# A change to a kernel

A Trainium2 kernel in raw Bass. Each change is traced through the code before it is run; then its result is given, and at the end why.

## The inputs

From the reference program:

~~~python
D_MODEL = 1024
BATCH = 1
SEQ = 128
DEPTH = 4
DEC_BATCH = 1
DEC_SEQ = 128
PAST_LEN = 128
GRID_W = 64
N_MIXERS = 4
N_HYENA = (DEPTH + 3) // 4
N_GLA = (DEPTH + 2) // 4
N_FNET = (DEPTH + 1) // 4
N_POOL = DEPTH // 4
HY_ORDER = 2
HY_BANDS = 8
HY_EMB = 1 + 2 * HY_BANDS
HY_FILTER_HIDDEN = 64
HY_FAST_DECAY = 0.3
HY_SLOW_DECAY = 1.5
HY_DECAY_TARGET = 1e-2
GLA_HEADS = 4
GLA_DK = D_MODEL // 2 // GLA_HEADS
GLA_DV = D_MODEL // GLA_HEADS
GLA_GATE_RANK = 16
GLA_GATE_NORMALIZER = 16.0
GLA_CHUNK = 64
FNET_GROUPS = 4
POOL_WINDOWS = (2, 4, 8, 16)
POOL_GROUP = D_MODEL // len(POOL_WINDOWS)
MOE_GROUPS = 4
MOE_PER_GROUP = 4
MOE_EXPERTS = MOE_GROUPS * MOE_PER_GROUP
MOE_HIDDEN = D_MODEL // 2
NORM_EPS = 1e-6
kernel_name = 'hybrid_diffusion_trunk_step'
~~~

The reference program's inputs, by name, type and shape:

~~~text
x_prompt: float32 [1, 128, 1024]
x_sample: float32 [1, 128, 1024]
state_gla: float32 [1, 1, 2, 4, 128, 256]
c: float32 [1, 1024]
c_ctx: float32 [1024]
w_ada: float32 [4, 1024, 6144]
b_ada: float32 [4, 6144]
norm_g: float32 [4, 2, 1024]
hy_w_in: float32 [1, 1024, 3072]
hy_b_in: float32 [1, 3072]
hy_conv_w: float32 [1, 3, 3072]
hy_conv_b: float32 [1, 3072]
hy_f_w1: float32 [1, 17, 64]
hy_f_b1: float32 [1, 64]
hy_f_freq: float32 [1, 64]
hy_f_w2: float32 [1, 64, 64]
hy_f_b2: float32 [1, 64]
hy_f_w3: float32 [1, 64, 4096]
hy_skip: float32 [1, 2, 1024]
hy_w_out: float32 [1, 1024, 1024]
hy_b_out: float32 [1, 1024]
gla_w_q: float32 [1, 1024, 512]
gla_w_k: float32 [1, 1024, 512]
gla_w_v: float32 [1, 1024, 1024]
gla_w_g: float32 [1, 1024, 1024]
gla_w_gk1: float32 [1, 2, 1024, 16]
gla_w_gk2: float32 [1, 2, 16, 512]
gla_b_gk: float32 [1, 2, 512]
gla_norm_g: float32 [1, 256]
gla_w_o: float32 [1, 1024, 1024]
fn_w_out: float32 [1, 1024, 1024]
fn_b_out: float32 [1, 1024]
pool_w: float32 [1, 4, 256, 256]
pool_b: float32 [1, 1024]
pool_scale: float32 [1, 1024]
moe_w_rg: float32 [4, 1024, 4]
moe_w_re: float32 [4, 1024, 16]
moe_w1: float32 [4, 16, 1024, 512]
moe_w3: float32 [4, 16, 1024, 512]
moe_w2: float32 [4, 16, 512, 1024]
final_g: float32 [1024]
~~~

## The kernel

This version passes the check below. Parts that the changes do not touch are left out, as marked.

~~~python
import math
from contextlib import ExitStack
import numpy as np
import concourse.bass as bass
from concourse import mybir
F32 = mybir.dt.float32
BF16 = mybir.dt.bfloat16
F32R = mybir.dt.float32r
I32 = mybir.dt.int32
U8 = mybir.dt.uint8
ALU = mybir.AluOpType
ACT = mybir.ActivationFunctionType
AX = mybir.AxisListType
D = 1024
L = 128
G = 2
NT = G * L
# ... lines 18 to 24 left out
HEADS, DK, DV, CH = 4, 128, 256, 64
# ... lines 26 to 58 left out
    inv_re[0] /= 2
    inv_im = -2 * sin.T / (2 * L)
    inv_im[0] = nyq / (2 * L)
    dft = np.concatenate([fwd_re, fwd_im, k_im, k_d, inv_re, inv_im], axis=1)
    bands = np.linspace(1e-4, HY_BANDS - 1, HY_BANDS)
    a = (2 * np.pi * n / L)[:, None] * bands[None]
    pos = np.concatenate([(n / L)[:, None], np.cos(a), -np.sin(a)], axis=-1).T
    deltas = np.linspace(math.log(1e-2) / 1.5, math.log(1e-2) / 0.3, D)
    window = np.exp(-np.linspace(0, 1, L)[:, None] * np.abs(deltas)[None])
    c = D // 4
    ch = 2 * np.pi * np.outer(np.arange(c), np.arange(c)) / c
    cs = np.concatenate([np.cos(ch), np.sin(ch)], axis=1).reshape(2, P, 2 * c).transpose(1, 0, 2).reshape(P, -1)
    tok = 2 * np.pi * np.outer(n, n) / L
    fnet = np.concatenate([cs, np.cos(tok) / math.sqrt(L * c), -np.sin(tok) / math.sqrt(L * c)], axis=1)
    def mean(length, k):
        m = np.zeros((length, length))
        for t in range(length):
            lo, hi = max(t - k // 2, 0), min(t + k - k // 2, length)
            m[t, lo:hi] = 1.0 / (hi - lo)
        return m
    pool = []
    for g in range(G):
        for k in WINDOWS:
            m = mean(L, k) if g == 0 else np.kron(mean(L // GRID_W, k), mean(GRID_W, k))
            pool.append((m - np.eye(L)).T)
    pool = np.concatenate(pool, axis=1)
    base = np.concatenate([np.eye(P), np.tile(np.arange(SLOTS), (P, 1)),
                           np.tile(np.arange(4, 0, -1), (P, 1))], axis=1)
    s, t = np.arange(P)[:, None] % CH, np.arange(P)[None]
    same = (np.arange(P)[:, None] // CH) == (t // CH)
    mask = np.concatenate([same & (s <= t % CH), same & (s >= t % CH)], axis=1)
    out = {"base": base, "upper": np.triu(np.ones((P, P)), 1), "dft": dft, "pos": pos, "window": window,
           "fnet": fnet, "pool": pool, "mask": mask}
    return {k: v.astype(np.float32) for k, v in out.items()}
def piece_stream():
    def ada(n, lo=0, hi=KD):
# ... lines 95 to 104 stand in the diff
        experts = [("moe", i, p, kind, q) for p in range(PAIRS) for kind in range(3) for q in range(SLABS)
                   if p or kind < 2]
        for what in before[i] + [("first", i)] + experts + [("further", i)]:
            if what[0] in ("first", "further"):
                out.append((what, None, None))
                continue
            out.append((what, at % RING, at // RING))
            at += 1
    return out
def build(nc, a):
    stream = piece_stream()
    where = {what: (slot, nth) for what, slot, nth in stream}
    ctx = ExitStack()
    sems = {}
    def s(name):
        if name not in sems:
            sems[name] = ctx.enter_context(nc.semaphore(name))
        return sems[name]
    def sb(name, shape, dt=F32):
        return ctx.enter_context(nc.sbuf_tensor(name, shape, dt))
    with ctx:
        ring = [sb(f"ring{i}", [P, SLAB]) for i in range(RING)]
        xT = sb("xT", [P, KD, G, L])
        hT = sb("hT", [P, KD, G, L])
        arena_at = nc.sbuf_base
        arena = sb("arena", [P, 20480])
        cm = sb("cm", [P, 1280])
        base = sb("base", [P, 196])
        ident, iota, tie = base[:, 0:128], base[:, 128:192], base[:, 192:196]
        ones = sb("ones", [P, P])
        ones16, upper16 = sb("ones16", [P, P], BF16), sb("upper16", [P, P], BF16)
        zeros = sb("zeros", [P, P], BF16)
        vec = sb("vec", [P, VECS])
        mod = sb("mod", [P, LAYERS, 48, G])
        scale = sb("scale", [P, LAYERS, 2, KD, G])
        condT = sb("condT", [P, KD, 32])
# ... lines 141 to 147 left out
        bank = [ctx.enter_context(nc.psum_tensor(f"bank{i}", [P, 512], F32)) for i in range(8)]
# ... lines 149 to 173 left out
        uT = ar(6144, 24, G, L)
# ... lines 175 to 203 left out
                    for i in range(LAYERS)]
        yb = ar(14336, 4, NT)
        fnp = ar(8192, G, 4, 512)
        fnm = ar(12288, KD, G, L)
        plr = ar(8192, G, 4, 256)
        qT, kT = ar(0, HEADS, G, L), ar(1024, HEADS, G, L)
        vrow = ar(2048, G, D)
        gT = ar(4096, KD, NT)
        gx, gt = ar(6144, 1024), ar(7168, 1024)
        e1, e2 = ar(8192, 1024), ar(9216, 1024)
        qe, ke, kdT = ar(10240, HEADS, G, L), ar(11264, HEADS, G, L), ar(12288, HEADS, G, L)
        reset = ar(11264, 1024)
        kdr = ar(13312, G, HEADS, P)
        sc = ar(14336, G, HEADS, P)
        s1c, s1l, s2 = ar(15360, HEADS, DV), ar(16384, HEADS, DV), ar(17408, HEADS, DV)
        s0 = ar(18432, 2, HEADS, DV)
        oT, osq, ors = ar(8192, KD, G, L), ar(10240, KD, NT), ar(6144, HEADS, NT)
        wg1 = cm[:, 0:256].rearrange("p (k r) -> p k r", k=KD)
        gk1 = cm[:, 0:NT]
        wg2 = cm[:, 256:1280].rearrange("p (d n) -> p d n", d=2)
        def psum_tok(b, n):
            return bank[b][:, 0:n * P].rearrange("p (a b) -> p a b", a=n)
        def rtv(lo, *dims):
            n = int(np.prod(dims))
            v = rt[:, lo:lo + n]
            if len(dims) == 1:
                return v
            names = "abcd"[:len(dims)]
            return v.rearrange(f"p ({' '.join(names)}) -> p {' '.join(names)}", **dict(zip(names, dims)))
        r_gd, r_ge = rtv(0, G, 4), rtv(8, G, 4)
        r_dd, r_de = rtv(16, G), rtv(18, G)
        r_gm, r_key, r_km, r_og = rtv(20, G), rtv(24, G, 4), rtv(32, G), rtv(40, G, 4)
        r_x4 = rtv(48, G, 4, 4)
        r_le, r_m1, r_o1, r_o2 = rtv(80, G, 4), rtv(88, G), rtv(96, G, 4), rtv(104, G, 4)
        r_le2, r_m2, r_sg, r_w1, r_w2 = rtv(112, G, 4), rtv(120, G), rtv(122, G), rtv(124, G), rtv(126, G)
        r_wt, r_mt, r_rk = rtv(128, G, 4), rtv(136, G, 4), rtv(144, G, EXPERTS)
# ... lines 240 to 246 stand in the diff
            if k == "ada":
                return "ada_mm", KD * what[1] + what[2] + 1
            if k == "w_in":
                return "win_mm", 2 * what[1] + 2
            if k in ("w_out", "wo", "fn"):
                return "res_mm", KD * {"w_out": 0, "wo": 1, "fn": 2}[k] + 2 * what[1] + 2
            if k == "pool":
                return "mix_mm", 16
            if k == "moe":
                return USED[what[3]], primed(SLABS * (PAIRS * what[1] + what[2]) + what[4] + 1)
            c = what[1]
            return "gla_proj", {"wq": 1 + c, "wk": 3 + c, "wv": 5 + 2 * (c // 2) + c % 2, "wg": 10 + 2 * c}[k]
        def source(what):
            k, c = what[:2]
            if k == "ada":
                return a["w_ada"][KD * c + what[2]]
            if k == "pool":
                return a["pool_w"][0]
            name = {"w_in": "hy_w_in", "w_out": "hy_w_out", "wo": "gla_w_o", "fn": "fn_w_out", "wq": "gla_w_q",
                    "wk": "gla_w_k", "wv": "gla_w_v", "wg": "gla_w_g"}[k]
            return a[name][c]
        USED = ["h1_mm", "h3_mm", "y_mm"]
        def expert_slab(n):
            return a["moe_w"][bass.ds(n, 1)].rearrange("o p n -> p (o n)")
        def prime(eng, *names):
            for pre in ("", "fb_"):
                for name in names:
                    eng.sem_inc(s(pre + name), 1)
        def primed(count):
            return count + 1
        def needed_rounds(eng, i):
            eng.wait_ge(s("rounds_known"), i + 1)
            return eng.value_load(over[0:1, 0:1], min_val=1, max_val=NT // SLOTS)
        def fb_count(eng, name):
            reg = eng.alloc_register(name)
# ... lines 282 to 307 left out
        def _(sp):
# ... lines 309 to 319 left out
            for what, slot, nth in stream:
# ... lines 321 to 333 left out
                if what[0] == "further":
                    i = what[1]
                    rounds = needed_rounds(sp, i)
                    def one_round(b):
                        for kind in range(3):
                            sp.wait_ge(s(USED[kind]), primed(SLABS * PAIRS * (i + 1)))
                        with sp.Fori(0, COUPLES) as c:
                            for j in range(2):
                                for kind in range(3):
                                    sp.wait_ge(s("fb_" + USED[kind]), primed(SLABS * (2 * (b + c) + j)))
                                    for q in range(SLABS):
                                        sp.dma_start(ring[where["moe", i, 1, kind, q][0]][:],
# ... lines 346 to 355 left out
                if what[0] == "moe":
# ... lines 357 to 369 left out
        def pe_gla(pe, arrived, ada, ada_turned, norm, h_ready, project, residual):
            ada(5, 0, 3)
            norm(2)
            ada(5, 3, 5)
# ... lines 374 to 376 left out
                last = mm(bank[4][0:32, 0:NT], wg1[:, k, :], hT[:, k].rearrange("p g t -> p (g t)"),
                          start=k == 0, stop=k == KD - 1)
            last.then_inc(s("gk1_mm"), 1)
            for w, name in enumerate(("wq", "wk")):
                for h in range(HEADS):
                    if h % 2 == 0:
                        w8 = arrived((name, h // 2), KD)
                    for k in range(KD):
                        last = mm(half(4 * w + h), w8[:, k, (h % 2) * P:(h % 2) * P + P],
                                  hT[:, k].rearrange("p g t -> p (g t)"), start=k == 0, stop=k == KD - 1)
                    if h % 2:
                        last.then_inc(s("gla_proj"), 1)
                if w == 0:
                    ada(5, 5, 8)
                    gates(pe, 0)
                    ada_turned(5)
            for c in range(4):
                w8 = arrived(("wv", c), KD)
                for g in range(G):
                    b = 2 * (c // 2) + g
                    if c % 2 == 0:
                        pe.wait_ge(s("qk_ready"), 1 + b)
                    for k in range(KD):
                        last = mm(bank[b][:, 256 * (c % 2):256 * (c % 2) + 256], hT[:, k, g], w8[:, k, :],
                                  start=k == 0, stop=k == KD - 1)
                    if c % 2:
                        last.then_inc(s("gla_proj"), 1)
            gates(pe, 1)
            pe.wait_ge(s("v_ready"), 4)
            for m in range(4):
                mm(bank[m][:], zeros[:], zeros[:, 0:1].broadcast_to([P, 512]), start=True, stop=False,
                   skip_group_check=True)
            def g_tiles(first, end):
                pe.wait_ge(s("mod_ready"), 6)
                for m in range(first, end):
                    if m == 3:
# ... lines 413 to 418 stand in the diff
                for g in range(G):
                    if g or d:
                        pe.wait_ge(s("kdr_ready"), 2 * d + g)
                    for h in range(HEADS):
                        last = tr(bank[6][:, h * P:h * P + P], kdT[:, h, g], ident)
                    last.then_inc(s("kd_tr"), 1)
            g_tiles(0, 1)
            for d in range(2):
                pe.wait_ge(s("qke_ready"), 2 * d + 2)
                pe.wait_ge(s("upd_read"), 3 * d) if d else pe.wait_ge(s("gate_x"), 2)
                for g in range(G):
                    for h in range(HEADS):
                        last = mm(bank[4 + g][:, h * P:h * P + P], ke[:, h, g], qe[:, h, g])
                    last.then_inc(s("scores_mm"), 1)
                if d == 0:
                    k_rows(0)
                    g_tiles(1, 2)
                else:
                    g_tiles(7, 8)
                for g in range(G):
                    pe.wait_ge(s("sc_ready"), 2 * d + g + 1)
                    for m in range(KD):
                        last = mm(half(m)[:, g * L:g * L + L], vrow[:, g, m * P:m * P + P], sc[:, g, m // 2, :],
                                  start=False, stop=False, skip_group_check=True)
                last.then_inc(s("intra_mm"), 1)
                pe.wait_ge(s("kdr_ready"), 2 * d + 2)
                pe.wait_ge(s("s0_loaded"), 32)
                steps = (((1, d), (1, d, s0[:, d])), ((0, d), (1, 1 - d, s1l)), ((0, 1 - d), (0, 1 - d, s1c)))
                for n, ((g, c), (gi, ci, st)) in enumerate(steps):
                    if n:
                        pe.wait_ge(s("upd_read"), 3 * d + n)
                    for h in range(HEADS):
                        last = mm(bank[4 + h // 2][:, (h % 2) * DV:(h % 2) * DV + DV],
                                  kdr[c * CH:c * CH + CH, g, h, :], vrow[c * CH:c * CH + CH, g, h * DV:h * DV + DV])
                    last.then_inc(s("upd_mm"), 1)
                    for m in range(KD):
                        last = mm(half(m)[:, gi * L + ci * CH:gi * L + ci * CH + CH],
                                  st[:, m // 2, (m % 2) * P:(m % 2) * P + P], qe[:, m // 2, gi, ci * CH:ci * CH + CH],
                                  start=False, stop=False, skip_group_check=True)
                last.then_inc(s("o_mm"), 1)
                if d == 0:
# ... lines 460 to 467 stand in the diff
                dst = bank[4 + h // 2][:, (h % 2) * NT:(h % 2) * NT + NT]
                for t in range(2):
# ... lines 470 to 477 stand in the diff
            else:
                pe.wait_ge(s("gate_x"), 1)
            for h in range(HEADS):
                last = mm(bank[4 + h // 2][:, (h % 2) * NT:(h % 2) * NT + NT], wg2[0:32, d, h * P:h * P + P],
                          gk1[0:32, :])
            last.then_inc(s("gate_mm"), 1)
        @block.tensor
        def _(pe):
            reg = fb_count(pe, "pe_extra_couples")
            prime(pe, "h1_mm", "h3_mm", "hidT_mm", "selT_mm", "y_mm", "scattered")
            def arrived(what, rows):
                slot, nth = where[what]
                pe.wait_ge(s(f"full{slot}"), 16 * (nth + 1))
# ... lines 491 to 497 stand in the diff
                        last = mm(ada_bank(n)[32 * j:32 * j + 32, :], condT[:, k, :], w[:, j, :],
                                  start=k == 0, stop=k == KD - 1)
                    last.then_inc(s("ada_mm"), 1)
            def ada_turned(n):
                pe.wait_ge(s("ada_rows"), n + 1)
                for t in range(4):
                    last = tr(ada_bank(n)[:, t * P:t * P + P], rows[:, t * P:t * P + P], ident)
                last.then_inc(s("ada_tr"), 1)
            def sum_squares(n, k):
                pe.wait_ge(s("squares"), KD * n + k + 1)
                ins = mm(bank[6][:, 0:NT], ones[:], hT[:, k].rearrange("p g t -> p (g t)"),
                         start=k == 0, stop=k == KD - 1)
                if k == KD - 1:
                    ins.then_inc(s("square_sum"), 1)
            def norm(n, beside=None):
                if n:
                    pe.wait_ge(s("squares_added"), (KD - 2) * n)
                for k in (0, KD - 1) if n else range(KD):
                    sum_squares(n, k)
                    if beside is not None:
                        ada(beside, 0 if k == 0 else 1, 1 if k == 0 else 4)
            def h_ready(n, k):
                pe.wait_ge(s("h0_ready"), KD * n + k + 1)
                pe.wait_ge(s("h1_ready"), KD * n + k + 1)
            def project(dst, name, m, done, rhs=None, ready=None):
                w = arrived((name, m // 2), KD)
                for k in range(KD):
                    if ready:
                        ready(k)
                    last = mm(dst, w[:, k, (m % 2) * P:(m % 2) * P + P],
                              (hT[:, k] if rhs is None else rhs[:, k]).rearrange("p g t -> p (g t)"),
                              start=k == 0, stop=k == KD - 1)
                last.then_inc(s(done), 1)
            def residual(i, name, rhs, ready=None, turned=None, beside=None):
                for m in range(KD):
                    if m >= 4:
                        pe.wait_ge(s("y_biased"), KD * i + m - 3)
                    project(bank[m % 4][:, 0:NT], name, m, "res_mm", rhs, ready if m == 0 else None)
                    if m == 0 and turned is not None:
                        ada_turned(turned)
                norm(2 * i + 1, beside)
# ... lines 539 to 598 left out
            def moe_round(i, turned):
# ... lines 600 to 602 left out
                if turned is not None:
                    ada_turned(turned)
                for p in range(PAIRS):
# ... lines 606 to 609 left out
                    def weights(kind, q):
# ... lines 611 to 613 left out
                        return arrived(("moe", i, p, kind, q), 2)
# ... lines 615 to 626 left out
                    if more:
# ... lines 628 to 631 left out
                        if p == 0 and turned is not None:
                            pe.wait_ge(s("mod_ready"), turned + 1)
# ... lines 634 to 643 left out
            def further_round(b, i):
                pre = "fb_"
                clear_sums()
                def couple(c, last_pair):
# ... lines 648 to 654 left out
                    for j in range(2):
                        n = 2 * (b + c) + j
                        def weights(kind, q):
                            pe.wait_ge(s(f"fb_full{kind}"), 16 * SLABS * (n + 1))
                            return ring[where["moe", i, 1, kind, q][0]][:].rearrange("p (k n) -> p k n", k=2)
# ... lines 660 to 671 left out
            def moe(i, beside=None):
                pe.wait_ge(s("rw_loaded"), 32 * (i + 1))
                for k in range(KD):
                    h_ready(2 * i + 1, k)
                    last = mm(bank[4][0:20, 0:NT], rw[:, k, :], hT[:, k].rearrange("p g t -> p (g t)"),
                              start=k == 0, stop=k == KD - 1)
                last.then_inc(s("logits_mm"), 1)
                for g in range(G):
                    for k in range(KD):
                        last = tr(bank[2 * g + k // 4][:, (k % 4) * P:(k % 4) * P + P], hT[:, k, g], ident)
                    if g == 0:
                        last.then_inc(s("htok_tr"), 1)
                        pe.wait_ge(s("logits"), i + 1)
                        for gg in range(G):
                            lt = tr(bank[5][:, gg * 32:gg * 32 + 20], lraw[0:20, gg * P:gg * P + P], ident[0:20, 0:20])
                        lt.then_inc(s("logits_tr"), 1)
                last.then_inc(s("htok_tr"), 1)
                if beside is not None:
                    ada(beside, 4, 8)
                pe.wait_ge(s("members"), i + 1)
                mb = [memb[:, g, :] for g in range(G)]
                mm(bank[4][:, 0:16], upper16[:], mb[0], start=True, stop=True)
                mm(bank[4][:, 16:32], upper16[:], mb[1], start=True, stop=False)
                mm(bank[4][:, 16:32], ones16[:], mb[0], start=False, stop=True)
                mm(bank[4][:, 32:48], ones16[:], mb[0], start=True, stop=False)
                mm(bank[4][:, 32:48], ones16[:], mb[1], start=False, stop=True).then_inc(s("ranks_mm"), 1)
                pe.wait_ge(s("htok_rest"), 4 * (i + 1))
                moe_round(i, beside)
                rounds = needed_rounds(pe, i)
                def one_round(b):
                    pe.wait_ge(s("x_added"), KD * (2 * i + 2))
                    pe.wait_ge(s("fb_rounds_added"), primed(b // COUPLES))
                    further_round(b, i)
                further_rounds(pe, i, rounds, reg, one_round)
# ... lines 706 to 747 left out
            ada(0, 0, 8)
            ada_turned(0)
            pe.wait_ge(s("spec_ready"), 12)
            for m in range(24):
                if m >= 4:
                    pe.wait_ge(s("up_ready"), m - 3)
                project(bank[m % 4][:, 0:NT], "w_in", m, "win_mm",
                        ready=(lambda k: h_ready(0, k)) if m == 0 else None)
            pe.wait_ge(s("up_ready"), 24)
            def to_rows(n):
# ... lines 758 to 763 left out
                for k in range(KD):
                    last = tr(bank[4 + k // 4][:, (k % 4) * P:(k % 4) * P + P], uT[:, k, n % G], ident)
# ... lines 766 to 769 left out
                    pe.wait_ge(s("prods"), 4 * n)
                for w, f in enumerate((FRE, FIM)):
                    for h in range(2):
                        last = mm(bank[2 * w + h][:], f, zt[:, n % G, h * 512:h * 512 + 512])
                last.then_inc(s("zf_mm"), 1)
            def inverse(n):
                pe.wait_ge(s("yspec"), 2 * n + 2)
                pe.wait_ge(s("zt_ready"), min(2 * n + 4, 8))
                if n:
                    pe.wait_ge(s("z_ready"), n)
                for k in range(KD):
                    dst = bank[4 + k // 4][:, (k % 4) * P:(k % 4) * P + P]
                    mm(dst, ysp[:, 0, k * P:k * P + P], IRE, start=True, stop=False)
                    last = mm(dst, ysp[:, 1, k * P:k * P + P], IIM, start=False, stop=True)
                last.then_inc(s("zi_mm"), 1)
            to_rows(0)
            ada(1, 0, 1)
            forward(0)
            to_rows(1)
            ada(1, 1, 5)
            forward(1)
            inverse(0)
            ada(1, 5, 8)
            ada(2, 0, 3)
            to_rows(2)
            ada_turned(1)
            ada(2, 3, 4)
            forward(2)
            inverse(1)
            ada(2, 4, 8)
            ada(3, 0, 2)
            to_rows(3)
            ada_turned(2)
            ada(3, 2, 3)
            forward(3)
            inverse(2)
# ... lines 806 to 816 stand in the diff
            pe.wait_ge(s("cm_loaded"), 16 * 5)
            cg, cl, sl = cm[:, 0:1024].rearrange("p (k n) -> p k n", k=2), cm[:, 1024:1152], cm[:, 1152:1280]
            for g in range(G):
                for r in range(4):
                    n = 4 * g + r
                    if n >= 4:
                        pe.wait_ge(s("mix_rows"), n - 3)
                    for k in range(2):
                        if g == 0:
                            h_ready(4, 2 * r + k)
                        last = mm(bank[n % 4][:], hT[:, 2 * r + k, g], cg[:, k, :], start=k == 0, stop=k == 1)
                    last.then_inc(s("mix_mm"), 1)
# ... lines 829 to 834 stand in the diff
                    mm(dst, rws[:, (m % 2) * P:(m % 2) * P + P], cl, start=True, stop=False)
# ... lines 836 to 845 stand in the diff
            pw = arrived(("pool", 0), KD)
            pe.wait_ge(s("cm_loaded"), 16 * 6)
            for g in range(G):
                for r in range(4):
                    n = 4 * g + r
                    dst = bank[n // 2][:, (n % 2) * 256:(n % 2) * 256 + 256]
                    for k in range(2):
                        if g == 0:
                            h_ready(6, 2 * r + k)
                        last = mm(dst, hT[:, 2 * r + k, g], pw[:, 2 * r + k, :], start=k == 0, stop=k == 1)
                    if r % 2:
                        last.then_inc(s("mix_mm"), 1)
            ada(10, 5, 8)
            pe.wait_ge(s("mix_rows"), 12 + 4)
            for m in range(KD):
                for g in range(G):
                    last = mm(half(m)[:, g * L:g * L + L], plr[:, g, m // 2, (m % 2) * P:(m % 2) * P + P],
                              cm[:, (4 * g + m // 2) * P:(4 * g + m // 2) * P + P])
                last.then_inc(s("res_mm"), 1)
                if m == 1:
                    ada_turned(10)
            ada(11, 0, 8)
            ada_turned(11)
            norm(7)
            moe(3)
            for g in range(G):
                for k in range(KD):
                    if g == 0:
                        pe.wait_ge(s("squares"), KD * 2 * LAYERS + k + 1)
                    last = tr(bank[4 * (1 - g) + k // 4][:, (k % 4) * P:(k % 4) * P + P], xT[:, k, g], ident)
                    if k % 4 == 3:
                        last.then_inc(s("out_tr"), 1)
                if g == 0:
                    norm(2 * LAYERS)
            pe.wait_ge(s("rstd_ready"), 2 * LAYERS + 1)
            for g in range(G):
# ... lines 882 to 884 left out
        def _(act):
# ... lines 886 to 919 left out
            def residual(i, bias, src):
                for m in range(KD):
                    act.wait_ge(s("res_mm"), KD * i + m + 1 if i < 3 else KD * i + (m | 1) + 1)
                    if m >= 4:
                        act.wait_ge(s("x_added"), KD * 2 * i + m - 3)
                    ins = dict(bias=vcol(bias, m)) if bias else {}
                    act_fn(yb[:, m % 4], src(m), ACT.Identity, **ins).then_inc(s("y_biased"), 1)
                    if m == 0:
                        load_log_exp()
                    square(2 * i + 1, m)
# ... lines 930 to 963 left out
            def moe(i):
                inverse_root(2 * i + 1)
                shift(2 * i + 1)
                act.wait_ge(s("logits_mm"), i + 1)
                act_fn(lraw[0:20, :], bank[4][0:20, 0:NT], ACT.Copy).then_inc(s("logits"), 1)
                for g in range(G):
                    act.wait_ge(s("htok_tr"), 2 * i + g + 1)
                    for h in range(2):
                        for dst in (htok_raw, htok[0]):
                            last = act_fn(dst[:, g, h * 512:h * 512 + 512], bank[2 * g + h][:], ACT.Copy)
                        last.then_inc(s("htok_big"), 1)
                    act.wait_ge(s("route_in"), 2 * i + g + 1)
                    act_fn(*route_exp[g], ACT.Exp).then_inc(s("route_exp"), 1)
                moe_round(i)
                rounds = needed_rounds(act, i)
                def one_round(b):
                    act.wait_ge(s("x_added"), KD * (2 * i + 2))
                    act.wait_ge(s("fb_rounds_added"), primed(b // COUPLES))
                    further_round(b)
                    act.wait_ge(s("fb_rounds_added"), primed(b // COUPLES + 1))
                further_rounds(act, i, rounds, reg, one_round)
# ... lines 985 to 1010 left out
            residual(0, "hy_b_out", quarter)
            moe(0)
# ... lines 1013 to 1043 left out
            def g_tiles(first, end):
                for m in range(first, end):
                    act.wait_ge(s("gla_proj"), 9 + m)
                    act_fn(gT[:, m], bank[g_bank(m)][:, 0:NT], ACT.Copy).then_inc(s("g_raw"), 1)
# ... lines 1048 to 1067 left out
            act.wait_ge(s("g_raw"), 8)
# ... lines 1069 to 1082 left out
            residual(1, None, quarter)
            moe(1)
# ... lines 1085 to 1089 left out
            for b in range(4):
                act.wait_ge(s("mix_mm"), 8 + b + 1)
                act_fn(fnm[:, 2 * b:2 * b + 2], bank[b][:].rearrange("p (h g t) -> p h g t", h=2, g=G), ACT.Copy) \
                    .then_inc(s("mix_rows"), 1)
            residual(2, "fn_b_out", quarter)
            moe(2)
# ... lines 1096 to 1101 left out
            residual(3, "pool_b", half)
            moe(3)
# ... lines 1104 to 1108 left out
        def _(dve):
# ... lines 1110 to 1119 left out
            def ada_rows(n):
                dve.wait_ge(s("ada_mm"), KD * (n + 1))
                if n:
                    dve.wait_ge(s("ada_tr"), n)
                v.tensor_copy(rows[:], ada_bank(n)[:]).then_inc(s("ada_rows"), 1)
            def ada_mod(n):
                i, q = n // 3, n % 3
                dve.wait_ge(s("ada_tr"), n + 1)
                src = ada_bank(n)[:].rearrange("p (t j r) -> p j t r", t=4, j=4)[:, :, :, 0:G]
                dst = mod[:, i, 16 * q:16 * q + 16].rearrange("p (j t) g -> p j t g", j=4)
                bia = b_ada(i, 16 * q, 16).rearrange("p (j t) -> p j t", j=4).unsqueeze(3).broadcast_to([P, 4, 4, G])
                tt(dst, src, bia, ALU.add).then_inc(s("mod_ready"), 1)
                dve.wait_ge(s("mod_ready"), n + 1)
                if q != 1:
                    w = q // 2
                    ng = vcol("norm_g", 16 * i + 8 * w, KD).unsqueeze(2).broadcast_to([P, KD, G])
                    chain(stt(scale[:, i, w], mod[:, i, 24 * w + 8:24 * w + 16], 1.0, ng, ALU.add, ALU.mult))
# ... lines 1137 to 1146 left out
            def residual(i, gate):
                for m in range(KD):
                    dve.wait_ge(s("y_biased"), KD * i + m + 1)
                    for g in range(G):
                        last = stt(xT[:, m, g], yb[:, m % 4, g * L:g * L + L], gate(m, g), xT[:, m, g],
                                   ALU.mult, ALU.add)
                    last.then_inc(s("x_added"), 1)
# ... lines 1154 to 1201 left out
            def moe_round(i, turned):
                dve.wait_ge(s("rounds_known"), i + 1)
                for p in range(PAIRS):
# ... lines 1205 to 1212 left out
                    if p == 0 and turned is not None:
                        ada_mod(turned)
# ... lines 1215 to 1237 left out
            def moe(i, beside=None):
# ... lines 1239 to 1277 left out
                if beside is not None:
                    ada_rows(beside)
                moe_round(i, beside)
# ... lines 1281 to 1346 left out
            ada_rows(0)
            ada_mod(0)
# ... lines 1349 to 1353 left out
            for m in range(24):
# ... lines 1355 to 1357 left out
                u, src = uT[:, m], up[:, m % 4]
                w = lambda t: vcol("hy_conv_w", 24 * t + m)
                chain(ts(u, src[:, :, 0:L], w(0), vcol("hy_conv_b", m), ALU.mult, ALU.add))
                chain(stt(u, src[:, :, 1:L + 1], w(1), u, ALU.mult, ALU.add))
                stt(u, src[:, :, 2:L + 2], w(2), u, ALU.mult, ALU.add).then_inc(s("conv_ready"), 1)
            def products(n):
                dve.wait_ge(s("zf_mm"), n + 1)
                for w, (ka, kb) in enumerate(((0, 1), (1, 2))):
                    if n:
                        dve.wait_ge(s("yspec"), 2 * n - 1 + w)
                    for dst, first, kk in ((prods[w][0], 0, ka), (prods[w][1], 2, kb)):
                        for h in range(2):
                            last = tt(dst[:, h * 512:h * 512 + 512], bank[first + h][:],
                                      spec[:, kk, n // 2, h * 512:h * 512 + 512], ALU.mult)
                        last.then_inc(s("prods"), 1)
            def gated(n):
                dve.wait_ge(s("zi_mm"), n + 1)
                dve.wait_ge(s("skip_ready"), n + 1)
                x_o = 8 * (n // 2 + 1)
                for h in range(2):
                    sk = vskip[n % 2].rearrange("p (k t) -> p k t", k=KD)[:, 4 * h:4 * h + 4]
                    chain(tt(sk, sk, psum_tok(4 + h, 4), ALU.add))
                    last = tt(uT[:, 4 * h:4 * h + 4, n % G], sk, uT[:, x_o + 4 * h:x_o + 4 * h + 4, n % G], ALU.mult)
                last.then_inc(s("z_ready"), 1)
            dve.wait_ge(s("conv_ready"), 24)
            products(0)
            products(1)
            gated(0)
            ada_rows(1)
            ada_mod(1)
            products(2)
            gated(1)
            ada_rows(2)
            ada_mod(2)
            products(3)
            gated(2)
# ... lines 1394 to 1401 stand in the diff
            fl = lambda x: x.rearrange("p h g t -> p (h g t)")
            def cumulate(d):
                if d:
                    dve.wait_ge(s("scores_mm"), 2)
                chain(v.memset(reset[:], 1.0))
                e = reset.rearrange("p (n t) -> p n t", t=CH)
                v.memset(e[:, :, 0:1] if d == 0 else e[:, :, CH - 1:CH], 0.0)
                dve.wait_ge(s("gate_ln"), d + 1)
                chain(stt(gx[:], gx[:], 0.0, gt[:], ALU.min, ALU.subtract))
                if d == 0:
                    v.tensor_tensor_scan(gt[:], reset[:], gx[:], 0.0, ALU.mult, ALU.add).then_inc(s("gate_cum"), 1)
                else:
                    v.tensor_tensor_scan(gt[:, ::-1], reset[:, ::-1], gx[:, ::-1], 0.0, ALU.mult, ALU.add) \
                        .then_inc(s("gate_cum"), 1)
                dve.wait_ge(s("gate_cum"), 2 * d + 1)
                b16 = gt.rearrange("p (n t) -> p n t", t=CH)
                bl = b16[:, :, CH - 1:CH] if d == 0 else b16[:, :, 0:1]
                tt(gx.rearrange("p (n t) -> p n t", t=CH), bl.broadcast_to([P, 16, CH]), b16, ALU.subtract) \
                    .then_inc(s("gate_cum"), 1)
            def keys(d):
                dve.wait_ge(s("qk_ready"), 4)
                dve.wait_ge(s("k_exp"), 2 * d + 1)
                tt(fl(ke), fl(kT), e2[:], ALU.mult).then_inc(s("qke_ready"), 1)
                dve.wait_ge(s("k_exp"), 2 * d + 2)
                if d:
                    dve.wait_ge(s("kd_tr"), 2)
                tt(fl(kdT), fl(kT), gx[:], ALU.mult).then_inc(s("kd_ready"), 1)
            def queries(d):
                dve.wait_ge(s("q_exp"), d + 1)
                if d:
                    dve.wait_ge(s("o_mm"), 1)
                tt(fl(qe), fl(qT), e1[:], ALU.mult).then_inc(s("qke_ready"), 1)
            def scores(d):
                dve.wait_ge(s("sc_clear"), 1)
                if d:
                    dve.wait_ge(s("intra_mm"), 1)
                for g in range(G):
                    dve.wait_ge(s("scores_mm"), 2 * d + g + 1)
                    if d:
                        v.memset(sc[:, g], 0.0).then_inc(s("sc_clear"), 1)
                        dve.wait_ge(s("sc_clear"), 2 + g)
                    v.copy_predicated(sc[:, g], mask[:, d, :].unsqueeze(1).broadcast_to([P, HEADS, P]),
                                      psum_tok(4 + g, 4)).then_inc(s("sc_ready"), 1)
            e4 = e1.rearrange("p (h g t) -> p h g t", h=HEADS, g=G)
            pu = lambda h: bank[4 + h // 2][:, (h % 2) * DV:(h % 2) * DV + DV]
            def states(d):
                dec = lambda h, g, c: e4[:, h, g, c * CH + CH - 1:c * CH + CH] if d == 0 else \
                    e4[:, h, g, c * CH:c * CH + 1]
                dve.wait_ge(s("s0_loaded"), 32)
                if d == 1:
                    dve.wait_ge(s("state_stored"), 16)
                    dve.wait_ge(s("o_mm"), 1)
                dve.wait_ge(s("upd_mm"), 3 * d + 1)
                for h in range(HEADS):
                    last = stt(s1l[:, h], s0[:, d, h], dec(h, 1, d), pu(h), ALU.mult, ALU.add)
                last.then_inc(s("upd_read"), 1)
                dve.wait_ge(s("upd_mm"), 3 * d + 2)
                for b in range(2):
                    last = v.tensor_copy(s1c[:, 2 * b:2 * b + 2], bank[4 + b][:].rearrange("p (h n) -> p h n", h=2))
                last.then_inc(s("upd_read"), 1)
                dve.wait_ge(s("upd_read"), 3 * d + 2)
                dve.wait_ge(s("upd_mm"), 3 * d + 3)
                for h in range(HEADS):
                    last = stt(s2[:, h], s1c[:, h], dec(h, 0, 1 - d), pu(h), ALU.mult, ALU.add)
                last.then_inc(s("upd_read"), 1)
            ada_rows(5)
            ada_mod(5)
            cumulate(0)
            keys(0)
            queries(0)
            v.memset(sc[:], 0.0).then_inc(s("sc_clear"), 1)
            scores(0)
            cumulate(1)
# ... lines 1475 to 1480 stand in the diff
            dve.wait_ge(s("o_mm"), 2)
            dve.wait_ge(s("upd_read"), 6)
            for m in range(KD):
                dve.wait_ge(s("osq_ready"), m // 2 + 1)
                last = stt(oT[:, m].rearrange("p g t -> p (g t)"), half(m), vcol("gla_norm_g", m % 2), gT[:, m],
                           ALU.mult, ALU.mult)
            chain(last)
            for m in range(KD):
# ... lines 1489 to 1503 stand in the diff
            gs = rtv(200, KD, G)
            chain(tt(gs, mod[:, 3, 16:24], vcol("pool_scale", 0, KD).unsqueeze(2).broadcast_to([P, KD, G]), ALU.mult))
            residual(3, lambda m, g: gs[:, m, g:g + 1])
            ada_rows(11)
            ada_mod(11)
            moe(3)
            dve.wait_ge(s("rstd_tr"), 1)
            chain(v.tensor_copy(rstd_col[:], bank[7][:, 0:NT].rearrange("p (g t) -> p g t", g=G)[:, :, 0]))
            dve.wait_ge(s("cm_loaded"), 16 * 7)
            for g in range(G):
                for h in range(2):
                    dve.wait_ge(s("out_tr"), 2 * g + h + 1)
                    stt(xout[:, g, h * 512:h * 512 + 512], bank[4 * (1 - g) + h][:], rstd_col[:, g:g + 1],
                        final_g[:, h * 512:h * 512 + 512], ALU.mult, ALU.mult).then_inc(s("out_rows"), 1)
        @block.gpsimd
        def _(pool):
            v = nc.gpsimd
            pool.dma_start(fsmall[0:HY_EMB, 0, :], a["c_pos"]).then_inc(s("filter_loaded"), 16)
            pool.dma_start(fsmall[0:HY_EMB, 1, 0:HY_HID], a["hy_f_w1"][0]).then_inc(s("filter_loaded"), 16)
            pool.dma_start(fsmall[0:HY_HID, 2, 0:HY_HID], a["hy_f_w2"][0]).then_inc(s("filter_loaded"), 16)
            pool.dma_start(upper, a["c_upper"]).then_inc(s("masks_loaded"), 16)
            pool.dma_start(mask32.rearrange("p d t -> p (d t)"), a["c_mask"]).then_inc(s("masks_loaded"), 16)
            def load_router(i):
                pool.dma_start(rw[:, :, 0:4], a["moe_w_rg"][i].rearrange("(k p) n -> p k n", p=P)) \
                    .then_inc(s("rw_loaded"), 16)
                pool.dma_start(rw[:, :, 4:20], a["moe_w_re"][i].rearrange("(k p) n -> p k n", p=P)) \
                    .then_inc(s("rw_loaded"), 16)
            def add_squares(n):
                for k in range(1, KD - 1):
                    pool.wait_ge(s("squares"), KD * n + k + 1)
                    if k > 1:
                        pool.wait_ge(s("squares_added"), (KD - 2) * (n - 1) + k - 1)
                    v.tensor_tensor(hT[:, 0], hT[:, 0], hT[:, k], ALU.add).then_inc(s("squares_added"), 1)
            def token_rests(i):
                for n in range(4):
                    pool.wait_ge(s("htok_big"), 4 * i + n + 1)
# ... lines 1540 to 1544 left out
            for n in range(4):
# ... lines 1546 to 1548 left out
                v.tensor_tensor(vskip[n % 2].rearrange("p (k t) -> p k t", k=KD), uT[:, 0:KD, n % G], coef, ALU.mult) \
# ... lines 1550 to 1633 left out
~~~

## The check

Each version is built for the chip and then run in the instruction-level simulator with its race detector on. The run must end, and the outputs must be finite and agree with the reference within bounds. A version can fail by a data race, a semaphore race, a deadlock, NaN or inf, wrong values, a read of memory that it has not written, or a refusal by the build. The simulator fills memory that was never written with NaN and refuses most reads of bytes that still belong to an earlier tile.

## Change 1, to the kernel above

~~~diff
--- before.py
+++ after.py
@@ -95,10 +95,10 @@
         return [("ada", n, k) for k in range(lo, hi)]
     def pieces(name, count):
         return [(name, c) for c in range(count)]
-    before = [ada(0) + pieces("w_in", 12) + ada(1) + ada(2) + ada(3) + pieces("w_out", 4) + ada(4),
+    before = [ada(0) + pieces("w_in", 12) + ada(1) + ada(2) + ada(3) + ada(4) + pieces("w_out", 4),
               ada(5, 0, 5) + pieces("wq", 2) + ada(5, 5) + pieces("wk", 2) + pieces("wv", 4) + pieces("wg", 4)
-              + ada(6) + pieces("wo", 4) + ada(7),
-              ada(8) + pieces("fn", 4) + ada(9),
+              + ada(6) + ada(7) + pieces("wo", 4),
+              ada(8) + ada(9) + pieces("fn", 4),
               ada(10, 0, 5) + pieces("pool", 1) + ada(10, 5) + ada(11)]
     out, at = [], 0
     for i in range(LAYERS):
@@ -240,7 +240,7 @@
         r_mx, r_rd = rtv(176, 1), rtv(177, 4)
         route_exp = [(r_ge, r_gd), (r_de, r_dd)]
         g_bank = lambda m: 6 if m in (3, 5) else 7
-        ada_bank = lambda n: bank[6 if n == 2 else 7]
+        ada_bank = lambda n: bank[6 if n in (2, 4) else 7]
         block = ctx.enter_context(nc.Block())
         def freed(what):
             k = what[0]
@@ -413,6 +413,8 @@
                         pe.wait_ge(s("kdr_ready"), 2)
                     if m:
                         pe.wait_ge(s("g_raw"), m - 1 if 3 <= m < 7 else m)
+                    if m == 7:
+                        pe.wait_ge(s("mod_ready"), 7)
                     project(bank[g_bank(m)][:, 0:NT], "wg", m, "gla_proj")
             def k_rows(d):
                 pe.wait_ge(s("kd_ready"), d + 1)
@@ -460,8 +462,11 @@
                     g_tiles(2, 7)
                     pe.wait_ge(s("g_raw"), 6)
                     k_rows(1)
+                    pe.wait_ge(s("g_raw"), 7)
+                    ada(6, 0, 8)
+                    ada_turned(6)
             pe.wait_ge(s("g_raw"), 8)
-            ada(6, 0, 3)
+            ada(7, 0, 3)
             pe.wait_ge(s("upd_read"), 6)
             for h in range(HEADS):
                 pe.wait_ge(s("osq_ready"), h + 1)
@@ -470,8 +475,8 @@
                     last = mm(dst, ones[:], osq[:, 2 * h + t], start=t == 0, stop=t == 1)
                 if h % 2:
                     last.then_inc(s("osum_mm"), 1)
-            ada(6, 3, 8)
-            residual(1, "wo", oT, lambda k: pe.wait_ge(s("o_ready"), k + 1), turned=6, beside=7)
+            ada(7, 3, 8)
+            residual(1, "wo", oT, lambda k: pe.wait_ge(s("o_ready"), k + 1), turned=7)
         def gates(pe, d):
             if d == 0:
                 pe.wait_ge(s("gk1_ready"), 1)
@@ -491,7 +496,7 @@
                 return ring[slot][:].rearrange("p (k n) -> p k n", k=rows)
             def ada(n, lo, hi):
                 if lo == 0 and n:
-                    pe.wait_ge(s("mod_ready"), {2: 1, 3: 2}.get(n, n))
+                    pe.wait_ge(s("mod_ready"), {2: 1, 3: 2, 4: 3}.get(n, n))
                 for k in range(lo, hi):
                     w = arrived(("ada", n, k), 4)
                     for j in range(4):
@@ -806,11 +811,12 @@
             ada(3, 3, 8)
             inverse(3)
             ada_turned(3)
+            ada(4, 0, 8)
             pe.wait_ge(s("z_ready"), 4)
-            residual(0, "w_out", rhs=uT, beside=4)
-            moe(0, 4)
+            residual(0, "w_out", rhs=uT, turned=4)
+            moe(0)
             pe_gla(pe, arrived, ada, ada_turned, norm, h_ready, project, residual)
-            moe(1, 7)
+            moe(1)
             ada(8, 0, 3)
             norm(4)
             ada(8, 3, 5)
@@ -829,6 +835,8 @@
             ada(8, 5, 8)
             pe.wait_ge(s("mix_rows"), 8)
             for m in range(KD):
+                if m == 2:
+                    ada_turned(8)
                 for g in range(G):
                     dst = half(m)[:, g * L:g * L + L]
                     rws = fnp[:, g, m // 2]
@@ -836,10 +844,10 @@
                     last = mm(dst, rws[:, 256 + (m % 2) * P:256 + (m % 2) * P + P], sl, start=False, stop=True)
                 if m % 2:
                     last.then_inc(s("mix_mm"), 1)
-            ada_turned(8)
+            ada(9, 0, 8)
             pe.wait_ge(s("mix_rows"), 8 + 4)
-            residual(2, "fn", rhs=fnm, beside=9)
-            moe(2, 9)
+            residual(2, "fn", rhs=fnm, turned=9)
+            moe(2)
             ada(10, 0, 3)
             norm(6)
             ada(10, 3, 5)
@@ -1394,8 +1402,10 @@
             ada_rows(3)
             gated(3)
             ada_mod(3)
+            ada_rows(4)
+            ada_mod(4)
             residual(0, g1(0))
-            moe(0, 4)
+            moe(0)
             norm(2)
             dve.wait_ge(s("gk1_mm"), 1)
             v.tensor_copy(gk1[0:32, :], bank[4][0:32, 0:NT]).then_inc(s("gk1_ready"), 1)
@@ -1475,6 +1485,8 @@
             states(0)
             keys(1)
             queries(1)
+            ada_rows(6)
+            ada_mod(6)
             scores(1)
             states(1)
             dve.wait_ge(s("g_ready"), 1)
@@ -1489,15 +1501,17 @@
                 dve.wait_ge(s("ors_ready"), m // 4 + 1)
                 o = oT[:, m].rearrange("p g t -> p (g t)")
                 tt(o, o, ors[:, m // 2], ALU.mult).then_inc(s("o_ready"), 1)
-            ada_rows(6)
+            ada_rows(7)
             residual(1, g1(1))
-            ada_mod(6)
-            moe(1, 7)
+            ada_mod(7)
+            moe(1)
             norm(4)
             ada_rows(8)
+            ada_mod(8)
+            ada_rows(9)
             residual(2, g1(2))
-            ada_mod(8)
-            moe(2, 9)
+            ada_mod(9)
+            moe(2)
             norm(6)
             ada_rows(10)
             ada_mod(10)
~~~

### Trace

1. Hunks, in order.
- `before`: the ring stream moves `ada(4)`, `ada(7)` and `ada(9)` ahead of `w_out`, `wo` and `fn`.
- `ada_bank`: n=4 moves from bank 7 to bank 6.
- `g_tiles`: tile m=7 adds a wait on `mod_ready` 7.
- PE, end of the d=0 pass: adds `g_raw` 7, `ada(6,0,8)`, `ada_turned(6)`.
- PE, later: `ada(7,0,3)` and `ada(7,3,8)` replace the `ada(6)` pieces; `residual` gets `turned=7` and no `beside`.
- `ada`: the bank wait for n=4 becomes `mod_ready` 3.
- PE layer 0: `ada(4,0,8)`, `turned=4`, `moe(0)`, `moe(1)`.
- PE layer 2: `ada_turned(8)` at m==2, `ada(9,0,8)`, `turned=9`, `moe(2)`.
- DVE: matching moves of `ada_rows`/`ada_mod` for 4, 6, 7, 8 and 9.

2. Does PE consume ring pieces in stream order? Layer 0: `ada(3,3,8)`, `ada(4,0,8)`, then `w_out`; the stream says the same. Layer 2: ada 8 (0-3, 3-5, 5-8), ada 9, `fn`; the same. Layer 1 has one inversion. `g_tiles(2,7)` at m=6 takes ("wg",3), but m=7 still needs that slot, and all eight pieces of `ada(6)` come between. SP must load eight pieces while wg3 is held, which takes at least nine slots. RING is not printed. The further round uses `where["moe", i, 1, kind, q][0]` for three kinds of SLABS pieces under separate counts, so 3·SLABS distinct slots are implied. For SLABS: a slab is 4·512 = 2048 floats (ada), and expert weights view it as 2 rows by 1024, two experts of 512 side by side. Eight row tiles then give SLABS=4, so RING ≥ 12.

3. Ring by hand with 12 slots. `ada(6,0)` stands at wg3+1 and replaces wg3−11, which is ("ada",5,6): freed. `ada(6,7)` at wg3+8 replaces wg3−4, ("wv",3), freed at `gla_proj` 8: done. `ada(7,0..2)` replace wg0 to wg2, freed at 10, 12, 14. `ada(7,3)` replaces wg3, freed at 16, which `g_tiles(7,8)` posts before `ada(7,...)`. No cycle follows from the ring. The `freed` formula for ada, `KD*n+k+1`, still matches, since ada numbers remain monotone on PE.

4. Layer 0, bank 6. `ada(4,0,8)` waits `mod_ready` 3. That is posted by `ada_mod(2)`, the last reader of bank 6 under ada 2. `to_rows` and `inverse` use banks 4 and 5, `forward` banks 0-3, ada 3 bank 7. So PE may write bank 6 while DVE reads bank 7 for mod 3. DVE then does `ada_rows(4)` (waits `ada_mm` 40 and `ada_tr` 4), and PE transposes at m==0 of `residual` after `ada_rows` 5. `ada_mod(4)` waits `ada_tr` 5. PE reaches that transpose after `z_ready` 4, posted by `gated(3)`, which precedes both on DVE. No cycle.

5. Can `norm(1)` write bank 6 (`mm(bank[6][:, 0:NT]`) while `ada_mod(4)` reads it? PE has no direct `mod_ready` wait there. DVE does `dve.wait_ge(s("mod_ready"), n + 1)` inside `ada_mod`, thus mod 4 is complete before the first `x_added`. PE waits `squares_added` 6 and `squares` 9; the squares are of the updated `xT`, so they should follow `x_added`. The body of `square` is left out. PE also waits `y_biased` KD*0+m−3 up to 4, and ACT at m=4 waits `x_added` 1 before posting `y_biased` 5 and before square 5. `squares_added` 6 needs squares 1 to 6 of this norm, hence comes after that printed wait. The order is therefore closed by `act.wait_ge(s("x_added"), KD * 2 * i + m - 3)` alone.

6. Layer 1, d=0 tail. Bank 7 was last used by tile m=6 (`g_bank(6)`=7). Its reader posts `g_raw` 7, and PE waits for 7 before `ada(6)`. `ada` also waits `mod_ready` 6, already met by `g_tiles`. `k_rows(1)` uses bank 6, separate.

7. Is there a cycle with DVE or ACT? DVE: `states(0)`, `keys(1)` (needs `kd_tr` 2, `k_exp`), `queries(1)` (needs `o_mm` 1, posted before `g_tiles(2,7)`), `ada_rows(6)` (`ada_mm` 56), `ada_mod(6)` (`ada_tr` 7), `scores(1)`. PE: `k_rows(1)` needs `kd_ready` 2 from `keys(1)`, then ada 6, then `ada_turned(6)`, then `qke_ready` 4. Every edge goes forward. ACT's copy of tile 6 needs only `gla_proj` 15. Its place among ACT's calls is left out; it would block only if it stood behind the d=1 scores. The old PE needed `g_raw` 7 at `g_tiles(7,8)`, before any `sc_ready` 3 wait, so nothing past those scores can stand before it.

8. Tile m=7 overwrites bank 7, which `ada_mod(6)` reads. The new wait on `mod_ready` 7 closes this; DVE posts it before `scores(1)`, which needs `scores_mm` 3, already issued. After the tile, `pe.wait_ge(s("g_raw"), 8)` precedes `ada(7,0,3)`, so ACT has read bank 7.

9. Ada 7: DVE `ada_rows(7)` waits `ada_mm` 64 and `ada_tr` 7; PE turns it at m==0; `ada_mod(7)` follows `residual(1)`. Meanwhile PE runs `norm(3)` on bank 6, logits on 4, transposes on 0-3 and 5. The later rounds wait `members` 2, which stems from routing after `ada_mod(7)` on DVE. Bank 7 is safe. `ada(8,0,3)` waits `mod_ready` 8: met.

10. Layer 2: all eight pieces of ada 8 are issued before the m loop, so `ada_rows(8)` can complete. At m==2 PE turns bank 7 while `half(m)` lies in banks 0-3. `mix_mm` counts are unchanged. DVE `ada_mod(8)` posts 9, and `ada(9,0,8)` waits 9. `ada_rows(9)` waits `ada_tr` 9, so `rows` is free. `residual` turns 9, `ada_mod(9)` posts 10, and `ada(10)` waits 10.

11. Are values ready when used? Gate g1(i) uses `mod` columns 16:24, from n=3i+1: 4 before residual(1), 7 before residual(2), 10 before residual(3). Layer 2 first-norm scale comes from n=6, layer 3's from n=9, both before norm(4) and norm(6). The second norm of layer 2 uses n=8, now earlier. Distinct `mod` and `scale` columns exclude overwriting.

12. Removed waits: in `moe_round`, `mod_ready` with `turned` None is skipped; steps 5 and 9 order the readers of ada 4 and 7 otherwise, `members` 3 orders that of ada 9 as `members` 2 does in step 9, and PE and DVE drop it together. Could `rows` be an arena view overlapping GLA data at its new time? Its allocation is left out; it is already written by `ada_rows(5)` in GLA and in every other phase, which suggests its own buffer, though that does not prove it.

13. Weighing: no fault found. The riskiest new access is the bank 6 reuse by `norm(1)` after `ada_mod(4)`, closed by `ada_mod`'s wait and the `x_added` chain; next is ada 6 holding wg3 in the ring, closed by at least 12 slots. The residual doubt is in unseen ACT order, RING and `rows`. The forecast is a pass.

Verdict before the run: it passes the check (chance of passing: 86 in 100).

### Result

The version passed the check. It also gave the right result on a Trainium2 chip.

## Why change 1 passed

A near version failed with a data race:

~~~text
PsumBankConflict: PSUM bank conflict (core 0): DVE READ(bank6) and the earlier PE WRITE(bank6) both use PSUM bank 6, partitions 0-31, and nothing orders them: the earlier instruction is PE instruction #599 and engine DVE is only synchronized with PE instructions through #598.
Prior Instruction I-2835 :  PE Matmult wait:S[squares]>=9 out=[dt.float32@bank6_set:[[512, 128], [1, 256]]] in=[dt.float32@hT_set:[[2048, 128], [1, 256]], dt.float32@ones_set:[[128, 128], [1, 128]]] start_tensor_calc=True stop_tensor_calc=False tile_size=(128, 128) tile_position=(0, 0) 
[cut]
~~~

From that version to this one:

~~~diff
--- before.py
+++ after.py
@@ -1404,6 +1404,6 @@
             ada_mod(3)
             ada_rows(4)
+            ada_mod(4)
             residual(0, g1(0))
-            ada_mod(4)
             moe(0)
             norm(2)
~~~

The easiest place to break is bank 6 in layer 0. `ada_bank` now puts n=4 there, and `norm(1)` writes the same bank by `mm(bank[6][:, 0:NT], ...)`. That matmul waits only for `squares_added` 6 and `squares` 9, never for `mod_ready` 5.

The position of `ada_mod(4)` before `residual(0, g1(0))` keeps it right. DVE reads bank 6, waits for `mod_ready` 5, and only then posts `x_added`. ACT waits for `x_added` from m=4 on, before its later squares. Pool's sixth addition needs `squares` 15, and PE needs that addition. The read therefore completes before the write.

The near version differs only in placing `ada_mod(4)` after `residual(0, g1(0))`. `x_added` then no longer covers the read, so PE's first `norm(1)` matmul, the one with `wait:S[squares]>=9`, can write while DVE has yet to read. The message names that write and a DVE read of bank 6. Moving `ada_mod(4)` is the only difference between the two versions, and `ada_mod(4)` reads bank 6, so the read is that of `ada_mod(4)`. The rule is in the message and in the Trainium skill's page on PSUM: two engines on one bank and quadrant must be ordered.

The trace in hindsight. The forecast was right. Step 5 decided it: it follows `squares_added` 6 back through ACT's `x_added` wait to `ada_mod`'s `mod_ready` wait, which is the order the near version loses. The last sentence of step 7 claims more than its argument gives. The old PE issued the d=1 score matmuls (`scores_mm` 3 and 4) before `g_tiles(7,8)`, so its `g_raw` 7 wait rules out only ACT work behind what PE issues after that wait. ACT work behind `scores_mm` 3 or 4 could have stood before the copy of tile 6 in the old version, and would block the new one. In step 5, "squares 1 to 6" are values of `k`; the count the sixth addition waits for is `squares` 15. The recount agrees for `ada_mm` 40, 56 and 64, `gla_proj` 15 and 16, and the ring distances wg3−11 and wg3−4. Steps 2 and 3 rest on an inferred RING of at least 12, step 7 partly on ACT's left-out order, and step 12 on a guess about `rows`. The pass settles the deadlock doubt in steps 2, 3 and 7 for this build, and shows no clash on `rows`, but it does not reveal RING itself.

To carry over. When a change moves a tensor's rows into a PSUM bank that a later matmul reuses without waiting on that reader's semaphore, trace the semaphores that matmul does wait on back to the reader's engine, and check that the read stands before the increment that starts the chain.
